# A change to a kernel

A Trainium2 kernel in Tile. Each change is traced through the code before it is run; then its result is given, and at the end why.

## The inputs

From the reference program:

~~~python
D_MODEL = 1024
BATCH = 1
SEQ = 256
DEPTH = 2
MEM_LEN = 256
HEAD_DIM = 64
SELF_WIDTH = 3 * D_MODEL // 4
N_MOBA_HEADS = SELF_WIDTH // HEAD_DIM
N_DIFF_HEADS = SELF_WIDTH // (2 * HEAD_DIM)
N_MEM_HEADS = 4
MEM_WIDTH = N_MEM_HEADS * HEAD_DIM
A_IN = 3 * SELF_WIDTH + MEM_WIDTH
B_IN = SELF_WIDTH + MEM_WIDTH
D_FF = 4 * D_MODEL
MOBA_BLOCK = 256
MOBA_TOPK = 3
Q_BLOCK = 128
MOBA_Q_CHUNK = 32
ROPE_THETA = 10000.0
EPS = 1e-6
NEG = -1e30
N_A_LAYERS = DEPTH // 2
N_B_LAYERS = DEPTH - N_A_LAYERS
N_HEADS = 16
HEAD_DIM_2 = D_MODEL // N_HEADS
D_FF_2 = ((8 * D_MODEL // 3 + 127) // 128) * 128
CONV_WIDTH = 3
CHUNK = 64
N_A_LAYERS_2 = DEPTH // 2
N_B_LAYERS_2 = DEPTH - N_A_LAYERS_2
RMS_EPS = 1e-6
FORGET_BIAS = 3.0
_drawn_inputs = setup_inputs
def setup_inputs(seed=0):
    out = dict(first_inputs(seed))
    for name, value in second_inputs(seed + 1).items():
        if name != "x":
            out[name + "_2"] = value
    return out
def setup_inputs(seed=0):
    import zlib
    import numpy as np
    out = dict(_drawn_inputs(seed))
    spreads = {}
    factors = {'a_lambda': 4.633,
     'a_subln': 2.685,
     'a_mem_norm': 8.0,
     'kv_norm': 6.894,
     'b_norm_attn': 8.0,
     'b_mem_norm': 8.0,
     'b_norm_mlp': 3.401,
     'fox_pre_g_2': 2.785}
    for name, (base, spread) in spreads.items():
        noise = np.random.default_rng([zlib.crc32(name.encode()), seed]).standard_normal(out[name].shape)
        drawn = base * np.exp(spread * noise) if base else spread * noise
        out[name] = __import__('jax').numpy.asarray(drawn.astype(out[name].dtype))
    for name, factor in factors.items():
        out[name] = (out[name] * factor).astype(out[name].dtype)
    return out
~~~

## The kernel

This version passes the check below.

~~~python
import math
from contextlib import ExitStack
import numpy as np
import concourse.bass as bass
import concourse.tile as tile
from concourse import mybir
F32 = mybir.dt.float32
F32R = mybir.dt.float32r
AF = mybir.ActivationFunctionType
ALU = mybir.AluOpType
PSUM = bass.MemoryType.PSUM
S, D, P = 256, 1024, 128
NT = S // P
KC = D // P
SELF_W = 768
F1 = 4 * D
F2 = ((8 * D // 3 + 127) // 128) * 128
H2 = 16
NEG = -1e30
EPS = 1e-6
LAM_INIT = 0.8 - 0.6 * math.exp(-0.3 * 0)
C_ID = 0
C_COS = C_ID + P
C_SIN = C_COS + 128
C_MASK = C_SIN + 128
C_STRICT = C_MASK + 256
C_TRI = C_STRICT + 256
C_ONE = C_TRI + P
C_N = C_ONE + 256
def const_table():
    c = np.zeros((P, C_N), np.float32)
    i = np.arange(P)
    c[:, C_ID:C_ID + P] = np.eye(P)
    half = 32
    inv = (1.0 / (np.float32(10000.0) ** (np.arange(half, dtype=np.float32) / half))).astype(np.float32)
    ang = np.arange(S, dtype=np.float32)[:, None] * inv[None, :]
    cos, sin = np.cos(ang).astype(np.float32), np.sin(ang).astype(np.float32)
    for t in range(NT):
        cc, ss = cos[t * P:(t + 1) * P], sin[t * P:(t + 1) * P]
        ct, st = np.concatenate([cc, cc], 1), np.concatenate([-ss, ss], 1)
        o = t * 64
        c[:, C_COS + o:C_COS + o + 64] = ct
        c[:, C_SIN + o:C_SIN + o + 64] = st
    c[:, C_MASK + P:C_MASK + 2 * P] = np.where(i[None, :] <= i[:, None], 0.0, NEG)
    c[:, C_STRICT + P:C_STRICT + 2 * P] = np.where(i[None, :] < i[:, None], 0.0, NEG)
    c[:, C_TRI:C_TRI + P] = np.where(i[:, None] <= i[None, :], 1.0, 0.0)
    c[:, C_ONE:C_ONE + 256] = 1.0
    return c
def body(ctx, tc, d, out):
    nc = tc.nc
    mm = nc.tensor.matmul
    act = nc.scalar.activation
    V = nc.vector
    cst = ctx.enter_context(tc.tile_pool(name="cst", bufs=1))
    wp = ctx.enter_context(tc.tile_pool(name="wp", bufs=1))
    ap_ = ctx.enter_context(tc.tile_pool(name="act", bufs=1))
    sm = ctx.enter_context(tc.tile_pool(name="sm", bufs=4))
    pp = ctx.enter_context(tc.tile_pool(name="pp", bufs=1, space=PSUM))
    O_BUFS = 2
    W_BUFS, RAW_BUFS, A_BUFS, T_BUFS, E_BUFS = 8, 3, 6, 3, 5
    nc.scalar.preload_act_table_set("natural_log_exp_and_others")
    def t512(name):
        return ap_.tile([P, 512], F32, name=name, tag="ev", bufs=E_BUFS)
    def a512(name, tag="at"):
        return ap_.tile([P, 512], F32, name=name, tag=tag, bufs=A_BUFS if tag == "at" else T_BUFS)
    def o256():
        return ap_.tile([P, 256], F32, name="on", tag="on", bufs=O_BUFS)
    def acc_tile(i=0):
        tag = ("acc", "pt", "po")[i]
        return pp.tile([P, 512], F32, name="acc", tag=tag, bufs=1 if i else 2)
    def tp_tile(tag="ht"):
        return pp.tile([P, 4, P], F32, name="tp", tag=tag, bufs=2 if tag == "ht" else 1)
    def sc_tile():
        return pp.tile([P, 512], F32, name="sc", tag="sc", bufs=2)
    def bc_row(ap1d, n):
        return bass.AP(tensor=ap1d.tensor, offset=ap1d.offset, ap=[[0, P], [1, n]])
    def gbc(ap1d):
        g = ap_.tile([P, D], F32, name="gb", tag="gb", bufs=1)
        with tc.issue_after(pows[3].ins):
            nc.gpsimd.dma_start(g, bc_row(ap1d, D))
        return g
    mem = ap_.tile([P, NT, D], F32, name="mem", tag="vt", bufs=1)
    x = cst.tile([P, NT, D], F32, name="x")
    con = cst.tile([P, C_N], F32, name="con")
    gr0, gr1 = t512("gr0"), t512("gr1")
    early = ["b_mem_norm", "a_norm_attn"]
    late = ["a_norm_mlp", "kv_norm", "b_norm_attn", "b_norm_mlp", "sb_pre_g_2", "kv_norm_g_2", "fox_pre_g_2",
            ("ffn_pre_g_2", 0), ("ffn_pre_g_2", 1)]
    def vec(n):
        if isinstance(n, tuple):
            return d[n[0]][n[1]]
        a = d[n]
        return a if len(a.shape) == 1 else a[0]
    def load_rows(dst, src, t):
        for c in range(2):
            cs = slice(c * 512, (c + 1) * 512)
            nc.sync.dma_start(dst[:, t, cs], src[0, t * P:(t + 1) * P, cs])
    load_rows(mem, d["mem"], 0)
    nc.scalar.dma_start(con[:, :P], d["con"][:, :P])
    nc.gpsimd.dma_start(gr0[:KC, :P], vec("a_mem_norm").rearrange("(c p) -> c p", p=P))
    ident = con[:, C_ID:C_ID + P]
    junk = cst.tile([P, 512], mybir.dt.bfloat16, name="junk")
    mhalf = cst.tile([P, 8], F32, name="mhalf")
    V.memset(mhalf, -0.5)
    gain = {}
    def to_columns(rows, n, dst):
        tp = tp_tile()
        nc.tensor.transpose(tp[:, 0, :n], rows[:n, :P], ident[:n, :n])
        V.tensor_copy(dst, tp[:, 0, :n])
    def gain_columns(rows, names, tag):
        g = cst.tile([P, len(names) * KC], F32, name=tag)
        to_columns(rows, len(names) * KC, g)
        for i, n in enumerate(names):
            gain[n] = g[:, i * KC:(i + 1) * KC]
    def load(kcs, segs):
        n = sum(s[2] for s in segs)
        r = wp.tile([P, 2048], F32, name="raw", tag="raw", bufs=RAW_BUFS)
        rv = r[:, :len(kcs) * n].rearrange("p (k n) -> p k n", n=n)
        o = 0
        for w, c0, m, _ in segs:
            wv = w.rearrange("(k p) n -> p k n", p=P)
            nc.sync.dma_start(rv[:, :, o:o + m], wv[:, kcs[0]:kcs[-1] + 1, c0:c0 + m])
            o += m
        return rv
    def split(rv, kcs, segs):
        K, n = rv.shape[1], rv.shape[2]
        per = 1 if n > 512 else 2
        res = []
        for k0 in range(0, K, per):
            k1 = min(K, k0 + per)
            hi = wp.tile([P, 1024], F32R, name="whi", tag="whi", bufs=W_BUFS)
            lo = wp.tile([P, 1024], F32R, name="wlo", tag="wlo", bufs=W_BUFS)
            hv = hi[:, :(k1 - k0) * n].rearrange("p (k n) -> p k n", n=n)
            lv = lo[:, :(k1 - k0) * n].rearrange("p (k n) -> p k n", n=n)
            if segs[0][3] is None:
                act(hv, rv[:, k0:k1], AF.Copy)
                V.tensor_tensor(lv, rv[:, k0:k1], hv.bitcast(F32), op=ALU.subtract)
            else:
                for k in range(k0, k1):
                    o = 0
                    for i, (_, _, m, g) in enumerate(segs):
                        if i + 1 < len(segs) and segs[i + 1][3] is g:
                            continue
                        e = sum(s[2] for s in segs[:i + 1])
                        gk = g[:, kcs[k]:kcs[k] + 1]
                        act(hv[:, k - k0, o:e], rv[:, k, o:e], AF.Copy, scale=gk)
                        V.scalar_tensor_tensor(lv[:, k - k0, o:e], rv[:, k, o:e], gk,
                                               hv[:, k - k0, o:e].bitcast(F32), op0=ALU.mult, op1=ALU.subtract)
                        o = e
            for k in range(k0, k1):
                res.append((hv[:, k - k0], lv[:, k - k0]))
        return res
    def weights(segs, between=None, after=()):
        pieces = [(0, 4), (4, 8)] if between is None else [(0, 2), (2, 4), (4, 8)]
        raw = []
        for a, b in pieces:
            kcs = list(range(a, b))
            raw.append((load(kcs, segs), kcs, segs))
            if between is not None and a == 0:
                between()
        with ExitStack() as order:
            for i in after:
                order.enter_context(tc.issue_after(i.ins))
            return [h for r in raw for h in split(*r)]
    def rows(w, k):
        segs = [(w, 0, D, None)]
        return split(load([k, k + 1], segs), [k, k + 1], segs)
    def mm3(acc, a, b, start, stop):
        mm(acc, lhsT=a[0], rhs=b[0], start=start, stop=False)
        mm(acc, lhsT=a[0], rhs=b[1], start=False, stop=False)
        mm(acc, lhsT=a[1], rhs=b[0], start=False, stop=stop)
    pows = []
    def power(ms, n):
        r = sm.tile([P, n], F32, name="rstd", bufs=6)
        pows.append(nc.gpsimd.tensor_tensor(r, ms, mhalf[:, :n], op=ALU.pow))
        return r
    def rstd_of(ss, n, width, scale):
        ms = sm.tile([P, n], F32, name="ms")
        q = scale ** -2
        V.tensor_scalar(ms, ss, q / width, q * EPS, op0=ALU.mult, op1=ALU.add)
        return power(ms, n)
    def row_rstd(lo, hi):
        ss = sm.tile([P, 2], F32, name="ss")
        for c, src in enumerate((lo, hi)):
            act(junk, src, AF.Square, accum_out=ss[:, c:c + 1])
        m0 = sm.tile([P, 1], F32, name="m0")
        V.tensor_scalar(m0, ss[:, 0:1], 1.0 / D, EPS, op0=ALU.mult, op1=ALU.add)
        ms = sm.tile([P, 1], F32, name="ms1")
        V.scalar_tensor_tensor(ms, ss[:, 1:2], 1.0 / D, m0, op0=ALU.mult, op1=ALU.add)
        return power(ms, 1)
    def x_rstd(t, src=None):
        src = x if src is None else src
        return row_rstd(src[:, t, :512], src[:, t, 512:])
    def yT_tiles():
        y = ap_.tile([P, KC, 2, S], F32R, name="yT", tag="yT", bufs=2)
        return y[:, :, 0], y[:, :, 1], y
    def to_T(dst, t, y, c0, g=None):
        n = y.shape[1] // P
        tp = tp_tile()
        for i in range(n):
            nc.tensor.transpose(tp[:, i, :], y[:, i * P:(i + 1) * P], ident)
        ts = slice(t * P, (t + 1) * P)
        if g is None:
            h, l = dst[0][:, c0:c0 + n, ts], dst[1][:, c0:c0 + n, ts]
            last = (act(h, tp[:, :n], AF.Copy),
                    V.tensor_tensor(l, tp[:, :n], h.bitcast(F32), op=ALU.subtract))
        else:
            for i in range(n):
                h, l = dst[0][:, c0 + i, ts], dst[1][:, c0 + i, ts]
                gk = g[:, c0 + i:c0 + i + 1]
                last = (act(h, tp[:, i], AF.Copy, scale=gk),
                        V.scalar_tensor_tensor(l, tp[:, i], gk, h.bitcast(F32), op0=ALU.mult, op1=ALU.subtract))
        return last
    def row_T(dst, t, xt, g=None, scale=None):
        for c in range(2):
            y = xt[:, c * 512:(c + 1) * 512]
            if scale is not None:
                ys = t512("y")
                V.tensor_scalar(ys, y, scale, None, op0=ALU.mult)
                y = ys
            last = to_T(dst, t, y, 4 * c, g)
        return last
    def tslice(yT, k, t):
        return (yT[0][:, k, t * P:(t + 1) * P], yT[1][:, k, t * P:(t + 1) * P])
    def mm_rows(acc, yT, t, ws):
        for k in range(KC):
            h = tslice(yT, k, t)[0]
            mm(acc, lhsT=h, rhs=ws[k][0], start=k == 0, stop=False)
            mm(acc, lhsT=h, rhs=ws[k][1], start=False, stop=False)
        for k in range(KC):
            mm(acc, lhsT=tslice(yT, k, t)[1], rhs=ws[k][0], start=False, stop=k == KC - 1)
    def proj(yT, segs, evac, ws=None):
        projs(yT, [(segs, evac)], None if ws is None else [ws])
    def projs(yT, parts, ws=None, after=()):
        if ws is None:
            ws = [weights(segs, after=after if i else ()) for i, (segs, _) in enumerate(parts)]
        for t in range(NT):
            for (segs, evac), w in zip(parts, ws):
                acc = acc_tile()[:, :sum(s[2] for s in segs)]
                mm_rows(acc, yT, t, w)
                evac(t, acc)
    def columns_T(acc, yT, ws, o):
        for k in range(KC):
            mm3(acc, tuple(h[:, o:o + P] for h in ws[k]), (yT[0][:, k, :], yT[1][:, k, :]), k == 0, k == KC - 1)
    def along_rows(rs):
        tp = tp_tile()
        for t in range(NT):
            nc.tensor.transpose(tp[:, t, :], rs[t].to_broadcast([P, P]), ident)
        R = cst.tile([P, S], F32, name="R", tag="R")
        V.tensor_copy(R, tp[:, :NT])
        return R
    def eighth(r):
        r8 = sm.tile([P, 1], F32, name="r8")
        V.tensor_scalar(r8, r, 0.125, None, op0=ALU.mult)
        return r8
    def rope(acc, t, r, dst):
        n = acc.shape[1]
        h = n // 64
        a = acc.rearrange("p (h s e) -> p h s e", s=2, e=32)
        cb, sb = C_COS + t * 64, C_SIN + t * 64
        cos = con[:, cb:cb + 64][:, None, :].to_broadcast([P, h, 64])
        t1, t2 = t512("rp1")[:, :n], t512("rp2")[:, :n]
        t2v = t2.rearrange("p (h s e) -> p h s e", s=2, e=32)
        V.scalar_tensor_tensor(t1.rearrange("p (h e) -> p h e", e=64), acc.rearrange("p (h e) -> p h e", e=64), r,
                               cos, op0=ALU.mult, op1=ALU.mult)
        for s in range(2):
            sn = con[:, sb + 32 * s:sb + 32 * s + 32][:, None, :].to_broadcast([P, h, 32])
            V.scalar_tensor_tensor(t2v[:, :, s], a[:, :, 1 - s], r, sn, op0=ALU.mult, op1=ALU.mult)
        V.tensor_tensor(dst, t1, t2, op=ALU.add)
    def heads_T(z, dst, t, p0):
        n = z.shape[1] // P
        tp = tp_tile()
        for i in range(n):
            nc.tensor.transpose(tp[:, i, :], z[:, i * P:(i + 1) * P], ident)
        act(dst[p0 // 4][:, p0 % 4:p0 % 4 + n, t * P:(t + 1) * P], tp[:, :n], AF.Copy)
    def scores(qs, ks, t, nk):
        n = len(qs[0])
        svs = [pairs(sc_tile(), nk, n) for _ in qs]
        for i in range(n):
            for sv, q, k in zip(svs, qs, ks):
                mm(sv[:, i], lhsT=q[i][:, t * P:(t + 1) * P], rhs=k[i][:, :nk], start=True, stop=True)
        return svs
    def row_scores(qT, kT, pr, t, nk, n=2):
        def heads(x):
            return [[x[pr // 4][c * 64:(c + 1) * 64, pr % 4 + j] for j in range(n)] for c in range(2)]
        return scores(heads(qT), heads(kT), t, nk)
    def pairs(tile_, nk, n=2):
        return tile_[:, :n * nk].rearrange("p (c k) -> p c k", c=n)
    def softmax_p(sv, causal, nk):
        n = sv.shape[1]
        p = pairs(a512("e"), nk, n)
        sums = sm.tile([P, n], F32, name="sums")
        nm = sm.tile([P, n], F32, name="nm")
        if causal:
            m = con[:, C_MASK + 256 - nk:C_MASK + 256]
            src = p
            for c in range(n):
                V.tensor_tensor_reduce(out=src[:, c], in0=sv[:, c], in1=m, scale=1.0, scalar=-3.0e38,
                                       op0=ALU.add, op1=ALU.max, accum_out=nm[:, c:c + 1])
        else:
            V.tensor_reduce(out=nm, in_=sv, op=ALU.max, axis=mybir.AxisListType.X)
            src = sv
        nn = sm.tile([P, n], F32, name="nn")
        V.tensor_scalar(nn, nm, -1.0, None, op0=ALU.mult)
        for c in range(n):
            act(p[:, c], src[:, c], AF.Exp, bias=nn[:, c:c + 1], accum_out=sums[:, c:c + 1])
        r = sm.tile([P, n], F32, name="rs")
        V.reciprocal(r, sums)
        return p, r
    def blocks_T(blocks):
        n = len(blocks)
        tp = tp_tile("pt")
        for i, b in enumerate(blocks):
            nc.tensor.transpose(tp[:, i, :], b, ident)
        pT = a512("pT", "pT")[:, :n * P].rearrange("p (n k) -> p n k", k=P)
        act(pT, tp[:, :n], AF.Copy)
        return pT
    def soft(sv, causal, nk):
        p, r = softmax_p(sv, causal, nk)
        for c in range(sv.shape[1]):
            V.tensor_scalar(p[:, c], p[:, c], r[:, c:c + 1], None, op0=ALU.mult)
        return p
    def weights_T(p, nk):
        return blocks_T([p[:, c, b * P:(b + 1) * P] for c in range(p.shape[1]) for b in range(nk // P)])
    def out_T(oT, t, o, c0):
        n = o.shape[1]
        h, l = (oT[i][:, c0:c0 + n, t * P:(t + 1) * P] for i in range(2))
        act(h, o, AF.Copy)
        V.tensor_tensor(l, o, h.bitcast(F32), op=ALU.subtract)
    def stick(sv, causal, nk):
        n = sv.shape[1]
        a, b = pairs(a512("ka"), nk, n), pairs(a512("kb"), nk, n)
        m = con[:, C_STRICT + 256 - nk:C_STRICT + 256][:, None, :].to_broadcast([P, n, nk])
        one = con[:, C_ONE:C_ONE + nk]
        V.tensor_tensor(a, sv, m, op=ALU.add)
        act(b, a, AF.Abs)
        act(b, b, AF.Exp, scale=-1.0)
        act(b, b, AF.Ln, bias=1.0)
        V.scalar_tensor_tensor(b, a, 0.0, b, op0=ALU.max, op1=ALU.add)
        for c in range(n):
            V.tensor_tensor_scan(out=b[:, c, ::-1], data0=one, data1=b[:, c, ::-1], initial=0.0,
                                 op0=ALU.mult, op1=ALU.add)
        V.tensor_tensor(a, a, b, op=ALU.subtract)
        act(a, a, AF.Exp)
        return a
    def quad(qT, kT, vcol, pr, t, causal, oT, c0, weigh=soft, n=2):
        nk = (t + 1) * P if causal else S
        nb = nk // P
        pTs = [weights_T(weigh(sv, causal, nk), nk) for sv in row_scores(qT, kT, pr, t, nk, n)]
        o = tp_tile("ht")
        for j in range(n):
            for b in range(nb):
                for c in range(2):
                    mm(o[c * 64:(c + 1) * 64, j], lhsT=vcol(b, 2 * (pr + j) + c), rhs=pTs[c][:, j * nb + b],
                       start=b == 0, stop=b == nb - 1)
        out_T(oT, t, o[:, :n], c0)
    def qk_tiles():
        return ([ap_.tile([P, 4, S], F32, name="qT", tag=f"q{i}", bufs=1) for i in range(2)],
                [ap_.tile([P, 4, S], F32, name="kT", tag=f"k{i}", bufs=1) for i in range(2)],
                ap_.tile([P, NT, D], F32, name="vt", tag="vt", bufs=1))
    def copy_to(dst, acc, scale):
        act(dst, acc, AF.Copy, scale=scale)
    class OutProj:
        def __init__(self, oT, w, order):
            self.oT, self.w, self.order, self.ws = oT, w, order, {}
        def run(self, t):
            a = [acc_tile(c + 1 if t else 0) for c in range(2)]
            todo = [(k, c) for k in self.order[:4] for c in range(2)] + [(k, c) for c in range(2) for k in self.order[4:]]
            for k, c in todo:
                if k not in self.ws:
                    k2 = k // 2 * 2
                    self.ws[k2], self.ws[k2 + 1] = rows(self.w, k2)
                b = tuple(h[:, c * 512:(c + 1) * 512] for h in self.ws[k])
                mm3(a[c], tslice(self.oT, k, t), b, k == self.order[0], k == self.order[-1])
            return a
    def add_residual(t, a, scale=None):
        for c in range(2):
            xs = x[:, t, c * 512:(c + 1) * 512]
            if scale is None:
                V.tensor_tensor(xs, a[c], xs, op=ALU.add)
            else:
                V.scalar_tensor_tensor(xs, a[c], scale, xs, op0=ALU.mult, op1=ALU.add)
    def add_post(t, a, g, then=None):
        r = row_rstd(a[0], a[1])
        ys = []
        for c in range(2):
            y = t512("py")
            V.tensor_tensor(y, a[c], g[:, c * 512:(c + 1) * 512], op=ALU.mult)
            ys.append(y)
        for c in range(2):
            xs = x[:, t, c * 512:(c + 1) * 512]
            V.scalar_tensor_tensor(xs, ys[c], r, xs, op0=ALU.mult, op1=ALU.add)
            if then is not None:
                then(t, c)
    n_u, last_gelu = [0], []
    def u_split(u):
        n_u[0] += 1
        hl = ap_.tile([P, 2, 512], F32R, name="u", tag=("q0", "q1", "k0", "k1")[n_u[0] % 4], bufs=1)
        hi, lo = hl[:, 0], hl[:, 1]
        act(hi, u, AF.Copy)
        V.tensor_tensor(lo, u, hi.bitcast(F32), op=ALU.subtract)
        return hi, lo
    def up_pair(yT, ws, o, j):
        s = t512("s")
        for i in range(2):
            b = sc_tile() if j == 0 else pp.tile([P, 512], F32, name="up", tag="ht", bufs=2)
            cs = slice(o + i * P, o + (i + 1) * P)
            for k in range(KC):
                mm(b, lhsT=ws[k][0][:, cs], rhs=yT[2][:, k].rearrange("p a s -> p (a s)"), start=k == 0, stop=False)
            for k in range(KC):
                mm(b[:, :S], lhsT=ws[k][1][:, cs], rhs=yT[0][:, k], start=False, stop=k == KC - 1)
            si = s[:, i * S:(i + 1) * S]
            act(si, b[:, S:], AF.Copy)
            V.tensor_tensor(si, b[:, :S], si, op=ALU.add)
        return s
    def up_tokens(yT, ws, f):
        pair = [None, None]
        for t in range(NT):
            acc = acc_tile()
            mm_rows(acc, yT, t, ws)
            ut = t512("ut")
            act(ut, acc, f)
            tp = tp_tile()
            for i in range(4):
                nc.tensor.transpose(tp[:, i, :], ut[:, i * P:(i + 1) * P], ident)
            for j in range(2):
                if t == 0:
                    pair[j] = t512("ur")
                pv = pair[j].rearrange("p (i s) -> p i s", s=S)
                act(pv[:, :, t * P:(t + 1) * P], tp[:, 2 * j:2 * j + 2], AF.Copy)
        return pair
    class Down:
        def __init__(self, w, n, finish, keep=3):
            self.w, self.n, self.finish, self.keep = w, n, finish, keep
            self.pend, self.accs = [], None
        def put(self, u, j):
            self.pend.append((u, j))
            if len(self.pend) > 1 and self.pend[0][1] < self.n - self.keep:
                self.go([self.pend.pop(0)])
        def go(self, items, last=False):
            if self.accs is None:
                self.accs = [[acc_tile(c + 1 if t else 0) for c in range(2)] for t in range(NT)]
            ws = [rows(self.w, 2 * j) for _, j in items]
            for t in range(NT):
                todo = [(u, j, wd, i, c) for (u, j), wd in zip(items, ws) for i in range(2) for c in range(2)]
                if last and t:
                    todo.sort(key=lambda e: e[4])
                for u, j, wd, i, c in todo:
                    o = i * S + t * P
                    a = (u[0][:, o:o + P], u[1][:, o:o + P])
                    b = tuple(h[:, c * 512:(c + 1) * 512] for h in wd[i])
                    mm3(self.accs[t][c], a, b, j == 0 and i == 0, j == self.n - 1 and i == 1)
                if last:
                    self.finish(t, self.accs[t])
        def end(self):
            self.go(self.pend, last=True)
    def mlp(yT, w_up, w_down, finish):
        dn = Down(w_down, F1 // 256, finish)
        for g in range(F1 // 512):
            ws = weights([(w_up, g * 512, 512, None)])
            rs = up_tokens(yT, ws, AF.Copy) if g == 0 else [None, None]
            for j in range(2):
                r = up_pair(yT, ws, j * 256, j) if rs[j] is None else rs[j]
                u = t512("u")
                V.scalar_tensor_tensor(u, r, 0.0, r, op0=ALU.max, op1=ALU.mult)
                dn.put(u_split(u), g * 2 + j)
        dn.end()
    def conv_ffn(yT, w_up, cw, cb, w_down, finish, chain):
        nch = F2 // P
        dn = Down(w_down, nch // 2, finish)
        for g in range(nch // 2):
            ws = weights([(w_up, g * 256, 256, None), (w_up, F2 + g * 256, 256, None)],
                         after=chain if g == 1 else ())
            hs = up_tokens(yT, ws, AF.Copy) if g == 0 else [None, None]
            cs = []
            for j in range(2):
                s = hs[j]
                if s is None:
                    s = up_pair(yT, ws, j * 256, j)
                h = t512("cv")
                for i in range(2):
                    ch = j * nch + 2 * g + i
                    hi, pi = h[:, i * S:(i + 1) * S], s[:, i * S:(i + 1) * S]
                    act(hi, pi, AF.Identity, scale=cw(2, ch), bias=cb(ch))
                    for tap, sh in ((1, 1), (0, 2)):
                        V.scalar_tensor_tensor(hi[:, sh:], pi[:, :S - sh], cw(tap, ch), hi[:, sh:],
                                               op0=ALU.mult, op1=ALU.add)
                cs.append(h)
            u = cs[0]
            last_gelu[:] = [act(u, u, AF.Gelu_apprx_tanh)]
            V.tensor_tensor(u, u, cs[1], op=ALU.mult)
            dn.put(u_split(u), g)
        dn.end()
    mkT, mv = {}, {}
    mT = yT_tiles()
    row_T(mT, 0, mem[:, 0])
    gain_columns(gr0, ["a_mem_norm"], "g_first")
    mr = []
    def kv_segs(l):
        return [(d[l + "_w_mem_kv"][0], 0, 512, gain[l + "_mem_norm"])]
    def mem_kv(l, ws=None):
        mkT[l] = [cst.tile([P, 2, S], F32, name="mkT" + l)]
        mv[l] = cst.tile([P, NT, 256], F32, name="mv" + l)
        def ev(t, acc):
            mk = t512("mk")
            copy_to(mk[:, :256], acc[:, :256], mr[t])
            copy_to(mv[l][:, t], acc[:, 256:], mr[t])
            heads_T(mk[:, :256], mkT[l], t, 0)
        proj(mT, kv_segs(l), ev, ws)
    def mem_attend(l, qmT, t, oT):
        quad(qmT, mkT[l], lambda b, h: mv[l][:, b, h * 64:(h + 1) * 64], 0, t, False, oT, 6)
    ws = weights(kv_segs("a"), lambda: load_rows(mem, d["mem"], 1))
    for i, n in enumerate(early):
        nc.sync.dma_start(gr1[i * KC:(i + 1) * KC, :P], vec(n).rearrange("(c p) -> c p", p=P))
    row_T(mT, 1, mem[:, 1])
    gain_columns(gr1, early, "g_early")
    mr += [x_rstd(t, mem) for t in range(NT)]
    mem_kv("a", ws)
    ws = weights(kv_segs("b"))
    for t in range(NT):
        load_rows(x, d["x"], t)
    nc.sync.dma_start(con[:, P:], d["con"][:, P:])
    xT = yT_tiles()
    for t in range(NT):
        row_T(xT, t, x[:, t], gain["a_norm_attn"])
    xr = [x_rstd(t) for t in range(NT)]
    mem_kv("b", ws)
    nch2 = 2 * F2 // P
    conv = [cst.tile([P, 4 * nch2], F32, name=f"conv{l}") for l in range(2)]
    small = ap_.tile([P, D], F32, name="small", tag="gb", bufs=1)
    gr2, lp = small[:, :P], small[:, P:P + 256]
    cr = small[:, 384:896].rearrange("p (l h e) -> p l h e", l=2, h=2)
    gsub = cst.tile([P, P], F32, name="gsub")
    with tc.issue_after(pows[-1].ins):
        nc.gpsimd.dma_start(lp, bc_row(d["a_lambda"], 256))
        nc.gpsimd.dma_start(gsub, bc_row(d["a_subln"], P))
        for i, n in enumerate(late):
            nc.gpsimd.dma_start(gr2[i * KC:(i + 1) * KC, :], vec(n).rearrange("(c p) -> c p", p=P))
        for l in range(2):
            for k in range(4):
                src = d["conv_w_2"][l, k] if k < 3 else d["conv_b_2"][l]
                nc.gpsimd.dma_start(cr[k % 2 * nch2:(k % 2 + 1) * nch2, l, k // 2],
                                    src.rearrange("(c p) -> c p", p=P))
    def tables():
        gain_columns(gr2, late, "g_late")
        for l in range(2):
            for h in range(2):
                to_columns(cr[:, l, h], 2 * nch2, conv[l][:, 2 * h * nch2:2 * (h + 1) * nch2])
    def layer_a(yT, rs):
        w = d["a_w_in"][0]
        qT, kT, v = qk_tiles()
        qmT = [cst.tile([P, 2, S], F32, name="qmT", tag="qmT")]
        oT = yT_tiles()
        r8 = [eighth(r) for r in rs]
        def turned(q):
            def f(t, acc):
                z = t512("z")
                rope(acc, t, r8[t] if q else rs[t], z)
                heads_T(z, qT if q else kT, t, 0)
            proj(yT, [(w, 0 if q else SELF_W, 512, None)], f)
        def qk_rest(t, acc):
            for q, dst, o in ((True, qT, 0), (False, kT, 256)):
                z = t512("z")[:, :256]
                rope(acc[:, o:o + 256], t, r8[t] if q else rs[t], z)
                heads_T(z, dst, t, 4)
        def v_first(t, acc):
            copy_to(v[:, t, 0:512], acc, rs[t])
        def v_qm(t, acc):
            copy_to(v[:, t, 512:768], acc[:, :256], rs[t])
            z = t512("z")[:, :256]
            V.tensor_scalar(z, acc[:, 256:], rs[t], 0.125, op0=ALU.mult, op1=ALU.mult)
            heads_T(z, qmT, t, 0)
        def diff(h, t, n=2):
            nk = (t + 1) * P
            nb = t + 1
            pr = [softmax_p(sv, True, nk) for sv in row_scores(qT, kT, h, t, nk, n)]
            nl = sm.tile([P, n], F32, name="nl")
            V.tensor_scalar(nl, pr[1][1], nlam, None, op0=ALU.mult)
            on = o256() if n == 2 else t512("on")
            wt = pr[0][0]
            for j in range(n):
                V.tensor_scalar(pr[1][0][:, j], pr[1][0][:, j], nl[:, j:j + 1], None, op0=ALU.mult)
                V.scalar_tensor_tensor(wt[:, j], pr[0][0][:, j], pr[0][1][:, j:j + 1], pr[1][0][:, j],
                                       op0=ALU.mult, op1=ALU.add)
            wT = blocks_T([wt[:, j, b * P:(b + 1) * P] for j in range(n) for b in range(nb)])
            o = tp_tile("po")
            for j in range(n):
                for b in range(nb):
                    mm(o[:, j], lhsT=wT[:, j * nb + b], rhs=v[:, b, (h + j) * P:(h + j + 1) * P],
                       start=b == 0, stop=b == nb - 1)
            ss = sm.tile([P, n], F32, name="ssd")
            for j in range(n):
                act(junk[:, :P], o[:, j], AF.Square, accum_out=ss[:, j:j + 1])
            rr = rstd_of(ss, n, P, 1.0 - LAM_INIT)
            for j in range(n):
                V.scalar_tensor_tensor(on[:, j * P:(j + 1) * P], o[:, j], rr[:, j:j + 1], gsub,
                                       op0=ALU.mult, op1=ALU.mult)
            to_T(oT, t, on, h)
        turned(False)
        turned(True)
        lpv = lp.rearrange("p (a e) -> p a e", e=64)
        lq = t512("lq")[:, :128].rearrange("p (a e) -> p a e", e=64)
        V.tensor_tensor(lq, lpv[:, 0:4:2], lpv[:, 1:4:2], op=ALU.mult)
        ls = sm.tile([P, 2], F32, name="ls")
        V.tensor_reduce(out=ls, in_=lq, op=ALU.add, axis=mybir.AxisListType.X)
        act(ls, ls, AF.Exp)
        nlam = cst.tile([P, 1], F32, name="nlam")
        V.scalar_tensor_tensor(nlam, ls[:, 1:2], -LAM_INIT, ls[:, 0:1], op0=ALU.add, op1=ALU.subtract)
        proj(yT, [(w, 2 * SELF_W, 512, None)], v_first)
        diff(0, 0, 4)
        proj(yT, [(w, 2 * SELF_W + 512, 256, None), (w, 3 * SELF_W, 256, None)], v_qm)
        diff(0, 1)
        tables()
        mem_attend("a", qmT, 0, oT)
        proj(yT, [(w, 4 * P, 256, None), (w, SELF_W + 4 * P, 256, None)], qk_rest)
        diff(2, 1)
        diff(4, 0)
        mem_attend("a", qmT, 1, oT)
        diff(4, 1)
        return OutProj(oT, d["a_w_out"][0], [0, 1, 2, 3, 6, 7, 4, 5])
    def layer_b(yT, rs, first):
        wkv, wq = d["w_kv"], d["b_w_in"][0]
        gk, gq = gain["kv_norm"], gain["b_norm_attn"]
        qT, kT, v = qk_tiles()
        qmT = [cst.tile([P, 2, S], F32, name="qmT", tag="qmT")]
        oT = yT_tiles()
        r8 = [eighth(r) for r in rs]
        def turned(q):
            def f(t, acc):
                z = t512("z")
                rope(acc, t, r8[t] if q else rs[t], z)
                heads_T(z, qT if q else kT, t, 0)
            proj(yT, [(wq, 0, 512, gq) if q else (wkv, 0, 512, gk)], f)
        def v_first(t, acc):
            copy_to(v[:, t, 0:512], acc, rs[t])
        def k_v(t, acc):
            copy_to(v[:, t, 512:768], acc[:, 256:], rs[t])
            z = t512("z")[:, :256]
            rope(acc[:, :256], t, rs[t], z)
            heads_T(z, kT, t, 4)
        def q_qm(t, acc):
            z = t512("z")
            rope(acc[:, :256], t, r8[t], z[:, :256])
            heads_T(z[:, :256], qT, t, 4)
            V.tensor_scalar(z[:, 256:], acc[:, 256:], rs[t], 0.125, op0=ALU.mult, op1=ALU.mult)
            heads_T(z[:, 256:], qmT, t, 0)
        def at(pr, t, n=2):
            quad(qT, kT, lambda b, h: v[:, b, h * 64:(h + 1) * 64], pr, t, True, oT, pr, n=n)
        turned(False)
        turned(True)
        proj(yT, [(wkv, SELF_W, 512, gk)], v_first)
        at(0, 0, 4)
        proj(yT, [(wq, 512, 256, gq), (wq, SELF_W, 256, gq)], q_qm)
        at(0, 1)
        mem_attend("b", qmT, 0, oT)
        proj(yT, [(wkv, 512, 256, gk), (wkv, SELF_W + 512, 256, gk)], k_v)
        at(2, 1)
        at(4, 0)
        mem_attend("b", qmT, 1, oT)
        at(4, 1)
        return OutProj(oT, d["b_w_out"][0], [0, 1, 2, 3, 6, 7, 4, 5])
    def layer_sb(yT, rs, first):
        w = d["sb_w_qkv_2"][0]
        qT, kT, v = qk_tiles()
        oT = yT_tiles()
        def qk(pr):
            ws = weights([(w, pr * P, 256, None), (w, D + pr * P, 256, None)])
            for i in range(2):
                acc = acc_tile()
                for j in range(2):
                    columns_T(acc[:, j * S:(j + 1) * S], yT, ws, (2 * j + i) * P)
                dst = (pr + i) // 4, (pr + i) % 4
                V.scalar_tensor_tensor(qT[dst[0]][:, dst[1]], acc[:, :S], 0.125, R, op0=ALU.mult, op1=ALU.mult)
                V.tensor_tensor(kT[dst[0]][:, dst[1]], acc[:, S:], R, op=ALU.mult)
        def vv(c):
            return ([(w, 2 * D + c * 512, 512, None)],
                    lambda t, acc: copy_to(v[:, t, c * 512:(c + 1) * 512], acc, rs[t]))
        def at(pr, t, n=2):
            quad(qT, kT, lambda b, h: v[:, b, h * 64:(h + 1) * 64], pr, t, True, oT, pr, stick, n)
        projs(yT, [vv(0), vv(1)], after=first)
        R = along_rows(rs)
        qk(0)
        qk(2)
        at(0, 0, 4)
        at(0, 1)
        qk(4)
        at(2, 1)
        qk(6)
        at(4, 0, 4)
        at(4, 1)
        at(6, 1)
        return OutProj(oT, d["sb_w_o_2"][0], list(range(KC)))
    def layer_fox(yT, rs, first):
        wkv, wq = d["w_kvf_2"], d["fox_w_q_2"][0]
        gk, gq = gain["kv_norm_g_2"], gain["fox_pre_g_2"]
        v = ap_.tile([P, NT, D], F32, name="vt", tag="vt", bufs=1)
        oT = yT_tiles()
        sums = tc.dram_tile([H2, 3, S], F32, name="sums")
        lf = cst.tile([P, NT, H2], F32, name="lf")
        bf = cst.tile([P, H2], F32, name="bf")
        with tc.issue_after(pows[3].ins):
            nc.gpsimd.dma_start(bf, bc_row(d["b_f_2"], H2))
        with tc.issue_after(last_gelu[0].ins):
            nc.scalar.preload_act_table_set("natural_log_exp_and_others")
        tri = con[:, C_TRI:C_TRI + P]
        one = con[:, C_ONE:C_ONE + P]
        lu = cst.tile([P, NT, H2], F32, name="lu")
        def v_f(t, acc):
            copy_to(v[:, t, D - 320:], acc[:, :320], rs[t])
            V.scalar_tensor_tensor(lu[:, t], acc[:, 320:], rs[t], bf, op0=ALU.mult, op1=ALU.add)
            if t == 0:
                return
            a = sm.tile([P, NT, H2], F32, name="fa", bufs=1)
            act(a, lu, AF.Abs)
            act(a, a, AF.Exp, scale=-1.0)
            act(a, a, AF.Ln, bias=1.0)
            V.scalar_tensor_tensor(lf, lu, 0.0, a, op0=ALU.min, op1=ALU.subtract)
            f = tp_tile()
            mm(f[:H2, 0], lhsT=lf[:, 0], rhs=tri, start=True, stop=True)
            mm(f[:H2, 1], lhsT=lf[:, 0], rhs=one, start=True, stop=False)
            mm(f[:H2, 1], lhsT=lf[:, 1], rhs=tri, start=False, stop=True)
            fr = ap_.tile([P, 4, S], F32, name="fr", tag="gb", bufs=1)
            act(fr[:H2, 0], f[:H2, :2], AF.Copy)
            act(fr[:H2, 2], f[:H2, :2], AF.Copy, scale=-1.0)
            V.memset(fr[:H2, 1], 1.0)
            nc.gpsimd.dma_start(sums, fr[:H2, :3])
        def vv(c0, n):
            return [(wkv, D + c0, n, gk)], lambda t, acc: copy_to(v[:, t, c0:c0 + n], acc, rs[t])
        aug = {}
        def qk(g):
            for q in (True, False):
                tag = "q" if q else "k"
                aug[g, q] = ap_.tile([P, 4, S], F32, name="aug", tag=tag + str(g % 2), bufs=1)
                row = 0 if q else 1
                nc.gpsimd.dma_start(aug[g, q][64:66], sums[g * 4:(g + 1) * 4, row:row + 2].rearrange("h r s -> r h s"))
            ws = weights([(wkv, g * 256, 256, gk), (wq, g * 256, 256, gq)])
            for i in range(2):
                acc = acc_tile()
                for j in range(2):
                    columns_T(acc[:, j * S:(j + 1) * S], yT, ws, (2 * j + i) * P)
                for c in range(2):
                    r = slice(c * 64, (c + 1) * 64)
                    V.tensor_tensor(aug[g, False][:64, 2 * i + c], acc[r, :S], R[r], op=ALU.mult)
                    V.scalar_tensor_tensor(aug[g, True][:64, 2 * i + c], acc[r, S:], 0.125, R[r],
                                           op0=ALU.mult, op1=ALU.mult)
        def at(g, t):
            nk = (t + 1) * P
            nb = t + 1
            o = tp_tile("ht")
            n = 2 if t else 4
            for h0 in range(0, 4, n):
                sv, = scores([[aug[g, True][:66, h0 + c] for c in range(n)]],
                             [[aug[g, False][:66, h0 + c] for c in range(n)]], t, nk)
                pT = weights_T(soft(sv, True, nk), nk)
                for j in range(0, n, 2):
                    for b in range(nb):
                        for c in range(2):
                            h = 4 * g + h0 + j + c
                            mm(o[c * 64:(c + 1) * 64, (h0 + j) // 2], lhsT=v[:, b, h * 64:(h + 1) * 64],
                               rhs=pT[:, (j + c) * nb + b], start=b == 0, stop=b == nb - 1)
            out_T(oT, t, o[:, :2], 2 * g)
        projs(yT, [([(wkv, 2 * D - 320, 320 + H2, gk)], v_f)])
        R = along_rows(rs)
        projs(yT, [vv(0, 384)])
        qk(0)
        qk(1)
        at(0, 0)
        at(0, 1)
        projs(yT, [vv(384, 320)])
        at(1, 0)
        qk(2)
        at(2, 0)
        at(1, 1)
        qk(3)
        at(3, 0)
        at(2, 1)
        at(3, 1)
        return OutProj(oT, d["fox_w_o_2"][0], list(range(KC)))
    def before_mlp(op, g):
        yT, r2 = yT_tiles(), []
        for t in range(NT):
            add_residual(t, op.run(t))
            row_T(yT, t, x[:, t], g)
            r = x_rstd(t)
            s = sm.tile([P, 1], F32, name="r2", bufs=4)
            V.tensor_tensor(s, r, r, op=ALU.mult)
            r2.append(s)
        return yT, r2
    def run_mlp(l, op):
        yT, r2 = before_mlp(op, gain[l + "_norm_mlp"])
        nxt = {}
        def finish(t, a):
            if t == 0:
                nxt["yT"], nxt["r"] = yT_tiles(), []
            add_residual(t, a, r2[t])
            if l == "b":
                if t == 0:
                    nxt["g"] = gbc(d["final_norm"])
                r = x_rstd(t)
                V.scalar_tensor_tensor(x[:, t], x[:, t], r, nxt["g"], op0=ALU.mult, op1=ALU.mult)
            last = row_T(nxt["yT"], t, x[:, t], gain["sb_pre_g_2"] if l == "b" else None)
            nxt.setdefault("last", last)
            nxt["r"].append(x_rstd(t))
        mlp(yT, d[l + "_w_up"][0], d[l + "_w_down"][0], finish)
        return nxt["yT"], nxt["r"], nxt["last"]
    def run_ffn(l, op, g_post):
        yT = yT_tiles()
        g = gbc(g_post)
        for t in range(NT):
            add_post(t, op.run(t), g)
            last = row_T(yT, t, x[:, t], gain["ffn_pre_g_2", l], x_rstd(t))
        g2 = gbc(d["ffn_post_g_2"][l])
        nxt = {}
        def store(t, c):
            nc.sync.dma_start(out[0, t * P:(t + 1) * P, c * 512:(c + 1) * 512], x[:, t, c * 512:(c + 1) * 512])
        def finish(t, a):
            add_post(t, a, g2, store if l else None)
            if l == 0:
                if t == 0:
                    nxt["yT"], nxt["r"] = yT_tiles(), []
                last = row_T(nxt["yT"], t, x[:, t])
                nxt.setdefault("last", last)
                nxt["r"].append(x_rstd(t))
        nn = 2 * F2 // P
        ct = conv[l]
        conv_ffn(yT, d["w_up_2"][l], lambda tap, ch: ct[:, tap * nn + ch:tap * nn + ch + 1],
                 lambda ch: ct[:, 3 * nn + ch:3 * nn + ch + 1], d["w_down_2"][l], finish, last)
        return nxt.get("yT"), nxt.get("r"), nxt.get("last")
    st = run_mlp("a", layer_a(xT, xr))
    st = run_mlp("b", layer_b(*st))
    st = run_ffn(0, layer_sb(*st), d["sb_post_g_2"][0])
    run_ffn(1, layer_fox(*st), d["fox_post_g_2"][0])
_INS = ["x", "mem", "a_norm_attn", "a_w_in", "a_lambda", "a_subln", "a_mem_norm", "a_w_mem_kv", "a_w_out",
        "a_norm_mlp", "a_w_up", "a_w_down", "kv_norm", "w_kv", "b_norm_attn", "b_w_in", "b_mem_norm",
        "b_w_mem_kv", "b_w_out", "b_norm_mlp", "b_w_up", "b_w_down", "final_norm", "sb_pre_g_2", "sb_w_qkv_2",
        "sb_w_o_2", "sb_post_g_2", "kv_norm_g_2", "w_kvf_2", "b_f_2", "fox_pre_g_2", "fox_w_q_2", "fox_w_o_2",
        "fox_post_g_2", "ffn_pre_g_2", "w_up_2", "conv_w_2", "conv_b_2", "w_down_2", "ffn_post_g_2"]
def kernel(**inputs):
    import concourse.bacc as bacc
    from concourse.bass_utils import run_bass_kernel_spmd
    nc = bacc.Bacc("TRN2", target_bir_lowering=False, num_devices=1)
    arrays, d = {}, {}
    for name in _INS:
        a = np.ascontiguousarray(inputs[name])
        arrays["in_" + name] = a
        d[name] = nc.dram_tensor("in_" + name, a.shape, mybir.dt.from_np(a.dtype), kind="ExternalInput").ap()
    con = const_table()
    arrays["in_con"] = con
    d["con"] = nc.dram_tensor("in_con", con.shape, F32, kind="ExternalInput").ap()
    out = nc.dram_tensor("out_h", (1, S, D), F32, kind="ExternalOutput").ap()
    with tile.TileContext(nc) as tc:
        with ExitStack() as ctx:
            body(ctx, tc, d, out)
    r = run_bass_kernel_spmd(nc, [arrays], core_ids=[0])
    return r.results[0]["out_h"]
~~~

## The check

Each version is built for the chip and then run in the instruction-level simulator with its race detector on. The run must end, and the outputs must be finite and agree with the reference within bounds. A version can fail by a data race, a semaphore race, a deadlock, NaN or inf, wrong values, a read of memory that it has not written, or a refusal by the build. The simulator fills memory that was never written with NaN and refuses most reads of bytes that still belong to an earlier tile. Tile gives a tile its slot at its first write; tiles of one tag take their slots in the order in which the code first writes them, while other ready work may be reordered; a deadlock over slots is found when the kernel is built. The race detector takes semaphore waits and drains, with what follows from them, as order. Queue order serves between TensorE's matmuls and transposes, except in the row-tile case below; on another engine it does not order a compute instruction's write after an earlier compute instruction's read, whatever the distance. It also counts as data races, when nothing orders them, two engines on one PSUM bank and 32-partition quadrant, reads included; two matmuls from different row tiles of one tiling mode into one bank and quadrant; and two Pool instructions in which different Q7 cores both read or both write the same 16 partitions, the cores being counted from each operand's start partition. A wait on an engine's compute instruction covers its earlier compute instructions. Most reads of SBUF or PSUM bytes last written under another tensor's name are refused, padding included.

## Change 1, to the kernel above

~~~diff
--- before.py
+++ after.py
@@ -249,6 +249,11 @@
         R = cst.tile([P, S], F32, name="R", tag="R")
         V.tensor_copy(R, tp[:, :NT])
         return R
+    def together(calls):
+        first = calls[0]()
+        with tc.issue_after(first.ins):
+            for c in calls[1:]:
+                c()
     def eighth(r):
         r8 = sm.tile([P, 1], F32, name="r8")
         V.tensor_scalar(r8, r, 0.125, None, op0=ALU.mult)
@@ -270,15 +275,14 @@
     def heads_T(z, dst, t, p0):
         n = z.shape[1] // P
         tp = tp_tile()
-        for i in range(n):
-            nc.tensor.transpose(tp[:, i, :], z[:, i * P:(i + 1) * P], ident)
+        together([lambda i=i: nc.tensor.transpose(tp[:, i, :], z[:, i * P:(i + 1) * P], ident) for i in range(n)])
         act(dst[p0 // 4][:, p0 % 4:p0 % 4 + n, t * P:(t + 1) * P], tp[:, :n], AF.Copy)
     def scores(qs, ks, t, nk):
         n = len(qs[0])
         svs = [pairs(sc_tile(), nk, n) for _ in qs]
-        for i in range(n):
-            for sv, q, k in zip(svs, qs, ks):
-                mm(sv[:, i], lhsT=q[i][:, t * P:(t + 1) * P], rhs=k[i][:, :nk], start=True, stop=True)
+        together([lambda sv=sv, q=q[i], k=k[i]: mm(sv[:, i], lhsT=q[:, t * P:(t + 1) * P], rhs=k[:, :nk],
+                                                   start=True, stop=True)
+                  for i in range(n) for sv, q, k in reversed(list(zip(svs, qs, ks)))])
         return svs
     def row_scores(qT, kT, pr, t, nk, n=2):
         def heads(x):
@@ -310,8 +314,8 @@
     def blocks_T(blocks):
         n = len(blocks)
         tp = tp_tile("pt")
-        for i, b in enumerate(blocks):
-            nc.tensor.transpose(tp[:, i, :], b, ident)
+        together([lambda i=i, b=b: nc.tensor.transpose(tp[:, i, :], b, ident)
+                  for i, b in reversed(list(enumerate(blocks)))])
         pT = a512("pT", "pT")[:, :n * P].rearrange("p (n k) -> p n k", k=P)
         act(pT, tp[:, :n], AF.Copy)
         return pT
@@ -348,11 +352,9 @@
         nb = nk // P
         pTs = [weights_T(weigh(sv, causal, nk), nk) for sv in row_scores(qT, kT, pr, t, nk, n)]
         o = tp_tile("ht")
-        for j in range(n):
-            for b in range(nb):
-                for c in range(2):
-                    mm(o[c * 64:(c + 1) * 64, j], lhsT=vcol(b, 2 * (pr + j) + c), rhs=pTs[c][:, j * nb + b],
-                       start=b == 0, stop=b == nb - 1)
+        together([lambda j=j, b=b, c=c: mm(o[c * 64:(c + 1) * 64, j], lhsT=vcol(b, 2 * (pr + j) + c),
+                                           rhs=pTs[c][:, j * nb + b], start=b == 0, stop=b == nb - 1)
+                  for j in range(n) for b in range(nb) for c in (1, 0)])
         out_T(oT, t, o[:, :n], c0)
     def qk_tiles():
         return ([ap_.tile([P, 4, S], F32, name="qT", tag=f"q{i}", bufs=1) for i in range(2)],
~~~

### Trace

1. Hunks, in order.
   - Hunk 1 adds `together(calls)`: `first = calls[0]()`, then the other calls inside `tc.issue_after(first.ins)`. It touches no memory by itself.
   - Hunk 2, `heads_T`: the n transposes into `tp` (tag "ht", bufs 2) go through `together`, order unchanged.
   - Hunk 3, `scores`: the matmuls into the "sc" tiles (bufs 2) go through `together`, and for each i the heads come in reverse order.
   - Hunk 4, `blocks_T`: the transposes into the "pt" tile (bufs 1) go through `together`, last block first.
   - Hunk 5, `quad`: the value matmuls into `o` ("ht") go through `together`, with c running 1, 0.
   - No shape, buffer count or tag changes.

2. The Python of the lambdas. Could a late binding make every call use the last index? `heads_T` binds `i=i`. `scores` binds `sv=sv, q=q[i], k=k[i]`, with t and nk fixed for the function call. `blocks_T` binds `i=i, b=b`, and `quad` binds `j=j, b=b, c=c`. `o`, `pTs`, `nb` and `vcol` are read from the enclosing function, and the calls run before those names can change. In `scores`, q after binding is the element `q[i]`, and the body slices `q[:, t * P:(t + 1) * P]`. That is the same operand as the old `q[i][:, ...]`. Each call returns the matmul's or transpose's handle, and `first.ins` is used as `pows[3].ins` and `last_gelu[0].ins` are used for other engines. The returned value of `nc.tensor.transpose` is used nowhere else in the printed code, so its `.ins` is a small remaining risk.

3. Can `issue_after` make a cycle? It adds a NoSync edge from `first` to each instruction traced in the block on the same engine. Every call in the four lists is a TensorE instruction traced after `first`, so each edge points forward in trace order. In `weights`, the `after` contexts enclose only `split`, which issues ScalarE and VectorE work and never reaches `heads_T` or `scores`. The edges do not nest with another group. Data edges also point forward, so the graph stays acyclic.

4. `heads_T` by hand. With z of 512 columns, n = 4: transpose 0 writes `tp[:, 0]`, then 1, 2 and 3 follow behind it. With z of 256 columns, n = 2. All source columns come from one z, which `rope` writes in a single final add for the 512-wide case. In `q_qm` of layer_b, z is written in two halves and each half is passed separately, with its own data dependency. The order is as before.

5. `scores`, first trip: layer_a, `diff(0, 0, 4)`, nk = 128, n = 4. The list is (i0, sv1), (i0, sv0), (i1, sv1), (i1, sv0), up to i3. sv1 reads partitions 64:128 of qT and kT, sv0 reads partitions 0:64. Do two row tiles share a bank? Each `sc_tile()` is 512 fp32, one 2 KiB bank, and two live tiles have two banks. sv1 only ever gets row tile 64 and sv0 only row tile 0. No bank takes both at once.

6. Does reuse of an "sc" slot bring the other row tile into the bank without a wait? The first write of the group is now into sv1, so sv1 takes the first free slot and sv0 the next. Suppose sv1 of the next group lands where the old sv0 was. The old sv0 was read by VectorE in `softmax_p` or `stick`, and that read waited for its matmuls. The new write waits for that reader through the slot's release. Matmul, reader, matmul are thus chained by semaphores, across row tiles as well.

7. Flags in `scores`. Each matmul has `start=True, stop=True`, so a start on columns of sv1 clears the bank's written bits but no data, and nothing later accumulates there. At n = 2, nk = 256 (`diff(0, 1)`) the two matmuls fill columns 0:256 and 256:512. The result does not depend on their order. Fox has a single sv, with K = 66 from partition 0, and reversing a one-entry list does nothing.

8. Slot deadlock on "sc". One group needs both slots. Group B's sv1 may be written when one slot is free, and sv0 waits for the other. What could hold that other slot? Group A's second tile, freed by its softmax or stick pass, which needs "at" tiles. Those "at" first writes precede B's in code order, and A's "at" tiles are freed by `blocks_T` at the latest, needing "pt", also earlier. With `stick` one head takes two "at" tiles and a pair takes four of six. Nothing in A waits for B, so the chain ends. The old order also needed both slots.

9. `blocks_T`, n = 4: the calls write `tp[:, 3]`, `[:, 2]`, `[:, 1]`, `[:, 0]`. For `soft` at nk = 256 the blocks are (c0,b0), (c0,b1), (c1,b0), (c1,b1); index 3 still receives block 3, since i and b are paired before the reversal. `act(pT, tp[:, :n])` reads all four after they are written. The transposes accumulate nothing, so a start flag between them destroys no sum. In `diff` with n = 4, nb = 1, the same holds. At n = 2, nb = 1 only two blocks would be written and two copied.

10. `quad` is the place where order could change values. Take t = 1, n = 2, nb = 2. The calls run (j0,b0,c1), (j0,b0,c0), (j0,b1,c1), (j0,b1,c0), (j1,b0,c1), up to (j1,b1,c0). c = 1 writes partitions 64:128, quadrants 2 and 3; c = 0 writes quadrants 0 and 1. Per the Trainium skill's PSUM page, a start clears the bits per bank and quadrant, so c = 1 does not touch c = 0. Within c = 1: j0 starts at b0 and ends at b1, then j1 starts. The group of j0 is complete before the start of j1 clears its bits, and data survives the clear.

11. Might the scheduler swap (j0,b1) and (j1,b0) for one c? Both write one bank of one tile, and the Tile order for two TensorE instructions on one bank is queue order. The new edge adds a constraint and removes none. With t = 0, nb = 1, every group is one matmul. The mem case has nk = 256, nb = 2, as traced.

12. Column tiles in `o`: both c use K = 128, thus all rows, with different column tiles on disjoint partitions. The row tile rule is not touched. `out_T` reads `o` after its last writers in both halves.

13. Does waiting for `pTs[1]` first block "ht"? The first write of `o` now needs both pT tiles. pT has three slots and a quad holds two. Their making uses "at", "pt" and "sc", never "ht", "acc" or "ev". Projections queued behind `o` for "ht" therefore cannot block it.

14. Weighing. No fault was met. The riskiest access is the sv1-before-sv0 write into "sc" banks from differing row tiles, closed by `svs = [pairs(sc_tile(), nk, n) for _ in qs]` with a bank per head and the reader between reuses. The second is the accumulation in `quad`, closed by c selecting separate quadrants while j and b keep their order. The forecast is that the version will pass.

Verdict before the run: it passes the check (chance of passing: 91 in 100).

### Result

The version read memory that it had not written, or went out of bounds.

~~~text
RuntimeError: Attempt to read data for psum tensor sc_713 (id: 29) accessed memory that's uninitialized
~~~

## Trying a fix

The message says that a read of PSUM tensor `sc_713` met unwritten data. It names neither the reading instruction nor the layer. In `scores` every column later read has a matmul, so a read that came too early is likely. Before the change, each i gave row tile 0 (`sv0`) and then row tile 64 (`sv1`), and the softmax or stick passes read `sv0` first and `sv1` last; each wait ended on its own row tile. `for sv, q, k in reversed(list(zip(svs, qs, ks)))` puts `sv0`'s last matmul behind `sv1`'s. The wait for `sv0` then already counts `sv1`, whose reader likely gets no wait of its own. The repair has to write the heads in the order of reading. `blocks_T` and `quad` use all rows and have one reader per tile, so they stay.

~~~diff
--- before.py
+++ after.py
@@ -283,5 +283,5 @@
         together([lambda sv=sv, q=q[i], k=k[i]: mm(sv[:, i], lhsT=q[:, t * P:(t + 1) * P], rhs=k[:, :nk],
                                                    start=True, stop=True)
-                  for i in range(n) for sv, q, k in reversed(list(zip(svs, qs, ks)))])
+                  for i in range(n) for sv, q, k in zip(svs, qs, ks)])
         return svs
     def row_scores(qT, kT, pr, t, nk, n=2):
~~~

With `zip(svs, qs, ks)` the last matmul of `sv1` again follows that of `sv0`, so the reader of `sv1` needs a later count and waits on its own row tile. `together` stays in all four places, with the reversed blocks and column halves. No tile or slot is added. The risk is that the grouping edges, not the head order, caused the early read, since the message names no reader; a fault hidden in `quad` or `blocks_T` is less likely. Chance of passing: 62 in 100.

The patched version read memory that it had not written, or went out of bounds.

~~~text
RuntimeError: Attempt to read data for psum tensor sc_713 (id: 29) accessed memory that's uninitialized
~~~

### A second try, on top of the first

The same read of `sc_713` still fails, so the first cause was wrong: the head order alone did not set it off. What the change still does to the "sc" tiles is `with tc.issue_after(first.ins):` around the matmuls of `scores`. Its edges all lead to the first call: with n = 4 seven matmuls hang on one, in two banks and on two row tiles, and none of these edges orders the seven. A reader needs all four columns of its bank, on its own row tile. Likely the regrouped order lets a read start before one of them has landed; the message names no reader, so this rests on elimination. The repair has to give the two heads their plain alternating issue back, and in the other groups to order each call behind the previous one, since `quad` has the same star of edges over starts and accumulations.

~~~diff
--- before.py
+++ after.py
@@ -252,7 +252,7 @@
     def together(calls):
         first = calls[0]()
-        with tc.issue_after(first.ins):
-            for c in calls[1:]:
-                c()
+        for c in calls[1:]:
+            with tc.issue_after(first.ins):
+                first = c()
     def eighth(r):
         r8 = sm.tile([P, 1], F32, name="r8")
@@ -281,7 +281,7 @@
         n = len(qs[0])
         svs = [pairs(sc_tile(), nk, n) for _ in qs]
-        together([lambda sv=sv, q=q[i], k=k[i]: mm(sv[:, i], lhsT=q[:, t * P:(t + 1) * P], rhs=k[:, :nk],
-                                                   start=True, stop=True)
-                  for i in range(n) for sv, q, k in zip(svs, qs, ks)])
+        for i in range(n):
+            for sv, q, k in zip(svs, qs, ks):
+                mm(sv[:, i], lhsT=q[i][:, t * P:(t + 1) * P], rhs=k[i][:, :nk], start=True, stop=True)
         return svs
     def row_scores(qT, kT, pr, t, nk, n=2):
~~~

The "sc" tiles are written again as in the version that passed, and the groups in `heads_T`, `blocks_T` and `quad` are chains in code order, so no start can pass an accumulation. The edges still point forward and no slot is added. The risk is that the early read comes from a schedule that the other groups or the reversed blocks shift, or that a second fault of theirs now shows. Chance of passing: 66 in 100.

The patched version passed the check.

The run confirms that the patched version passes; it was not run on a chip. The fault is cured by calling `mm` in a plain loop, not by the order both tries guessed at. "In `scores` every column later read has a matmul" is false: in the failing version only the last column block had one. The first try's claim of one reader per tile does not hold for `quad` either: `out_T` reads `o` in `act` and again in `V.tensor_tensor`. The chain in `together` is more order than this fault needs. Grouping and head reversal in `scores` are given up.

## Why change 1 failed

In `scores`, the lambda binds `sv=sv, q=q[i], k=k[i]`, but its body uses `sv[:, i]` with `i` free. All the lambdas of the comprehension share one `i`, and `together(calls)` receives the finished list, so even `calls[0]()` sees `i == n - 1`.

In `diff(0, 0, 4)`, n = 4 and nk = 128: four matmuls per tile, with the right q and k, all write `sv[:, 3]`, columns 384:512. Columns 0:384 are never written, and `softmax_p` reads from c = 0. The first patch kept the free `i` and was refused alike. The deciding rule is Python's late binding. The original plain loop called `mm` at once; adding `i=i` to the defaults would mend the index and keep the grouping, though that version was not run.

A chip would be harmed: by the Trainium skill's PSUM page nothing resets data, so the softmax takes stale bank contents as scores, and `start=True` makes the matmuls overwrite each other in the last block.

The trace in hindsight. Step 2 failed. It asked the right question, then wrote "`scores` binds `sv=sv, q=q[i], k=k[i]`, with t and nk fixed for the function call". It never checked the free `i` in `mm(sv[:, i], ...)`. The neighbouring `lambda i=i, b=b` and `lambda j=j, b=b, c=c` showed the missing default.

Step 5 carried the error on: the operands follow its order, but with n = 4 the output index is 3 in every call. Step 7's "two matmuls fill columns 0:256 and 256:512" is false too: at n = 2 both write 256:512, so the last matmul wins and the order does matter. Its remark on fox overlooked that the same lambda breaks the fox scores. Step 14 therefore ranked slot reuse as the main risk. Both tries also looked for an order. The second patch removed the lambda along with the grouping in `scores`, so its pass does not show that order was at fault.

To carry over. When immediate calls in a loop become lambdas run after a comprehension ends, list every free name in each lambda body, output indices included, and check that each loop variable is bound when the lambda is made, for instance as a default; then recount which columns the calls write.
